# A change to a kernel

A Trainium2 kernel in raw Bass. Each change is traced through the code before it is run; then its result is given, and at the end why.

## The inputs

From the reference program:

~~~python
D_MODEL = 1024
BATCH = 1
SEQ = 512
DEPTH = 2
DEC_BATCH = 1
DEC_SEQ = 32
PAST_LEN = 1024
CHUNK = 64
HEAD_DIM = 64
A_HEADS = D_MODEL // 256
A_V_DIM = 2 * HEAD_DIM
A_WIDTH = A_HEADS * A_V_DIM
R_HEADS = D_MODEL // 256
R_KEY_DIM = HEAD_DIM
R_V_DIM = HEAD_DIM
R_WIDTH = R_HEADS * R_V_DIM
C_WIDTH = D_MODEL // 4
CONV_WIDTH = 31
MIX_WIDTH = A_WIDTH + R_WIDTH + C_WIDTH
_IN_COLS = [A_HEADS * 2 * HEAD_DIM, A_HEADS * 2 * HEAD_DIM, A_WIDTH,
            R_HEADS * R_KEY_DIM, R_HEADS * R_KEY_DIM, R_WIDTH, R_WIDTH, 2 * C_WIDTH]
IN_WIDTH = sum(_IN_COLS)
IN_SPLITS = [sum(_IN_COLS[:i + 1]) for i in range(len(_IN_COLS) - 1)]
N_BUCKETS = 32
MAX_DISTANCE = 128
Q_BLOCK = 128
ROPE_BASE = 10000.0
N_EXPERTS = 16
N_GROUPS = 4
EXPERTS_PER_GROUP = N_EXPERTS // N_GROUPS
TOP_K = 2
D_EXPERT = 512
PLE_DIM = 256
ALPHA = (2 * DEPTH) ** 0.25
BETA = (8 * DEPTH) ** -0.25
LN_EPS = 1e-5
NEG_INF = -1e30
kernel_name = "hybrid_streaming_encoder_step"
~~~

The reference program's inputs, by name, type and shape:

~~~text
x_prompt: float32 [1, 512, 1024]
x_sample: float32 [1, 32, 1024]
p_prompt: float32 [2, 1, 512, 256]
p_sample: float32 [2, 1, 32, 256]
cache_k: float32 [2, 1, 1024, 4, 128]
cache_v: float32 [2, 1, 1024, 4, 128]
state_ret: float32 [2, 1, 4, 64, 64]
state_conv: float32 [2, 1, 30, 256]
ln_emb_g: float32 [1024]
ln_emb_b: float32 [1024]
rel_bias: float32 [32, 4]
w_router: float32 [1024, 16]
b_router: float32 [16]
w_in: float32 [2, 1024, 3072]
lam_q1: float32 [2, 64]
lam_k1: float32 [2, 64]
lam_q2: float32 [2, 64]
lam_k2: float32 [2, 64]
subln_g: float32 [2, 128]
dw_w: float32 [2, 31, 256]
dw_b: float32 [2, 256]
conv_ln_g: float32 [2, 256]
conv_ln_b: float32 [2, 256]
w_out: float32 [2, 1024, 1024]
ln1_g: float32 [2, 1024]
ln1_b: float32 [2, 1024]
w_exp_gate: float32 [2, 16, 1024, 512]
w_exp_up: float32 [2, 16, 1024, 512]
w_exp_down: float32 [2, 16, 512, 1024]
ln2_g: float32 [2, 1024]
ln2_b: float32 [2, 1024]
w_ple_gate: float32 [2, 1024, 1024]
b_ple_gate: float32 [2, 1024]
w_ple_proj: float32 [2, 256, 1024]
~~~

## The kernel

This version passes the check below. Parts that the changes do not touch are left out, as marked.

~~~python
from contextlib import ExitStack
import numpy as np
import concourse.bass as bass
from concourse import mybir
F32 = mybir.dt.float32
I32 = mybir.dt.int32
BF16 = mybir.dt.bfloat16
ALU = mybir.AluOpType
ACT = mybir.ActivationFunctionType
X = mybir.AxisListType.X
P = 128
D = 1024
# ... lines 13 to 15 left out
TILES = 5
# ... lines 17 to 23 left out
NE = 16
# ... lines 25 to 31 left out
HALFROWS = 64
MAXTILE = (2 * TOK - NE) // HALFROWS + NE
MAXROUND = -(-MAXTILE // 2)
MINROUND = -(-(-(-2 * TOK // HALFROWS)) // 2)
# ... lines 36 to 49 left out
def span(t):
    return slice(t * P, t * P + ROWS[t])
# ... lines 52 to 57 left out
def bank_plan():
# ... lines 59 to 85 left out
    where, used = {}, [0] * 8
    n, held = 7, False
    for key in keys + late:
# ... lines 89 to 95 left out
        if key is not None:
            where[key] = (b, used[b])
# ... lines 98 to 100 left out
    return where, used
# ... lines 102 to 105 left out
BEFORE_BLOCKS = len(UNITS)
UNITS += [("pg", n, k) for n in range(2) for k in range(2)]
UNIT_AT = {u: (n % SLOTS, n // SLOTS) for n, u in enumerate(UNITS)}
SLOT_USES = len(UNITS) // SLOTS
assert len(UNITS) % SLOTS == 0
BLOCK_UNITS = [("gate", 0), ("gate", 1), ("up", 0), ("up", 1), ("down", 0), ("down", 1)]
BLOCK_SLOT = {u: (BEFORE_BLOCKS + n) % SLOTS for n, u in enumerate(BLOCK_UNITS)}
UNIT_ROOM = {u: n for n, u in enumerate(BLOCK_UNITS)}
ROOTS = ["conv"] + [("att", i) for i in range(4)] + ["ret", "samp"]
ROOTS += [("ln1", t) for t in MIX_ORDER] + [("ln2", t) for t in range(TILES)]
ROOT_AT = {k: n for n, k in enumerate(ROOTS)}
TURNS = [(rows, t) for rows in ("conv", "ret") for t in range(TILES)]
UNITS_ATT = [(i, h) for i in range(4) for h in range(H)]
# ... lines 119 to 125 stand in the diff
    large = 8 + (np.log(nf / np.float32(8)) / np.float32(np.log(16.0)) * np.float32(8)).astype(np.int32)
    bucket = np.where(rel > 0, 16, 0) + np.where(n < 8, n, np.minimum(large, 15))
    c["bucket"] = (bucket[None, :] == np.arange(32)[:, None]).astype(np.float32)
    pos = np.zeros((P, TILES))
    for t in range(TILES):
        pos[:, t] = np.arange(P) + (t * P if t < 4 else PAST)
    freq = 1.0 / (np.float32(10000.0) ** np.linspace(0.0, 1.0, 32, dtype=np.float32))
    ang = (pos.astype(np.float32)[:, :, None] * freq.astype(np.float32)).astype(np.float32)
    c["rot"] = np.stack([np.cos(ang.astype(np.float64)), np.sin(ang.astype(np.float64))], 1).astype(np.float32)
    lg = np.log1p(-np.exp2(-5.0 - np.arange(H)))
    i = np.arange(P)
    m = np.zeros((P, 2, 2, P))
    for h in range(H):
        d = i[None, :] - i[:, None]
        m[:, h % 2, h // 2, :] = np.where(d >= 0, np.exp(np.maximum(d, 0) * lg[h]), 0.0) * HD ** -0.5
    c["decay"] = m.astype(np.float32)
    r = np.zeros((P, 4, 4))
    for h in range(H):
        r[:, 0, (h % 2) * 2 + h // 2] = np.exp((i + 1) * lg[h])
        r[:, 1, h] = np.exp((P - 1 - i) * lg[h]) * HD ** -0.5
        r[:DEC, 2, h] = np.exp((DEC - 1 - i[:DEC]) * lg[h]) * HD ** -0.5
        r[HD * (h % 2):HD * (h % 2) + HD, 3, h // 2] = np.exp(P * lg[h])
        r[HD * (h % 2):HD * (h % 2) + HD, 3, 2 + h // 2] = np.exp(DEC * lg[h])
# ... lines 149 to 155 stand in the diff
    li = np.array([0.8 - 0.6 * np.exp(-0.3 * l) for l in range(DEPTH)])
    c["lam0"] = np.stack([li, 1.0 - li], 1).astype(np.float32)
    return c
def encoder_step(nc, a, o, c):
    ctx = ExitStack()
    with ctx:
        def sb(name, shape, dt=F32):
            return ctx.enter_context(nc.sbuf_tensor(name, list(shape), dt))
        def sem(name):
            return ctx.enter_context(nc.semaphore(name))
        psum = ctx.enter_context(nc.psum_tensor("psum", [P, 8, 512], F32))
        bank = [psum[:, i, :] for i in range(8)]
        ring = sb("ring", [P, SLOTS, 4, 512])
# ... lines 169 to 172 left out
        region = sb("region", [P, 23552])
        def part(at, *shape):
            n = int(np.prod(shape))
# ... lines 176 to 220 left out
        assert at <= H * TOK + 4096
        yg, at = part(H * TOK + 4096, 4, 2 * D)
        yg = yg.rearrange("p b (n d) -> p b n d", n=2)
        assert at == after_back
        wp, at = part(H * TOK + 8192, 2, D)
        prow, at = part(at, TILES, PLE)
        assert at <= after_back
        plp, at = part(after_back, TILES, D)
        lnp1, _ = part(after_back, 2, D)
        ye_at = at
        ye, at = part(at, D)
        pleT, _ = part(ye_at, 2, TOK)
# ... lines 233 to 239 stand in the diff
        hits, _ = part(512, 2 * TILES, MAXROUND)
        marks = region[:, 672:832].bitcast(BF16).rearrange("p (i n) -> p i n", i=2 * TILES)
        hot = region[:, 1536:2176].bitcast(BF16).rearrange("p (i n) -> p i n", i=2 * TILES)
        at = 2 * D
        b_rows, at = part(at, 3, 512)
        boh, at = part(at, NREL)
        relb, at = part(at, H)
        assert at <= zero_at
        zero, _ = part(zero_at, D)
        ident = sb("ident", [P, P])
# ... lines 250 to 261 stand in the diff
        lamv = sb("lamv", [P, 4, HD])
        lam0 = sb("lam0", [P, 2])
        subg = sb("subg", [P, VD])
        clnp = sb("clnp", [P, 2, CH])
        hw = sb("hw", [HD, CH])
        hwT = sb("hwT", [P, 2, HD])
        rst = sb("rst", [P, 7, 2, HD])
        tails = sb("tails", [CW - 1, 4, P])
        half = sb("half", [P, 20])
        rq = sb("rq", [P, 20])
        rr = sb("rr", [P, 20])
        cst = sb("conv_st", [P, TILES, 6])
# ... lines 274 to 283 left out
        gsel = sb("gsel", [P, 2, TILES])
        cumf = sb("cumf", [1, 2])
        ints = sb("ints", [P, 32], I32)
# ... lines 287 to 297 left out
        free = [sem(f"bank_free{i}") for i in range(8)]
# ... lines 299 to 304 left out
        consts_in = sem("consts_in")
# ... lines 306 to 319 left out
        seated = sem("seated")
# ... lines 321 to 378 left out
        rt_max = sem("router_max")
        picked = sem("picked")
        assigned = sem("assigned")
# ... lines 382 to 407 left out
        def use(key):
            return WHERE[key][0]
        def B(key):
            return bank[WHERE[key][0]]
# ... lines 412 to 423 left out
        def _(sp_):
            e = sp_
            def hold(signal, count):
                e.wait_ge(signal, count)
                e.sem_inc(sp_pass, 1)
# ... lines 429 to 458 left out
            for l in range(DEPTH):
# ... lines 460 to 467 left out
                        hold(*released(l, UNITS[n - SLOTS]))
                    if u[0] == "in":
                        src = one(w_in[:, L, u[2], :, u[1], :])
                    elif u[0] == "wo":
                        src = one(w_out[:, L, u[2], :, u[1], :])
                    elif u[0] == "pg":
                        src = one(w_pg[:, L, u[2], :, u[1], :])
                    else:
                        src = one((ck if u[0] == "ck" else cv)[:, L, u[1], :, :])
                    e.dma_start(slot(u), src).then_inc(w_full[UNIT_AT[u][0]], 16)
                for u in UNITS[:2]:
                    unit(u)
# ... lines 480 to 487 stand in the diff
                hold(ring_free, l + 1)
                e.wait_ge(hw_zero, 1)
                e.dma_start(hw[0:CW - 1, :], a["state_conv"][L, 0].rearrange("l t c -> (l t) c")).then_inc(hw_in, 16)
                e.dma_start(hw[32:32 + CW, :], a["dw_w"][L].rearrange("l t c -> (l t) c")).then_inc(hw_in, 16)
                e.dma_start(hw[HD - 1:HD, :], a["dw_b"][L]).then_inc(hw_in, 16)
                for u in UNITS[2:6]:
                    unit(u)
                for n, name in enumerate(("lam_q1", "lam_k1", "lam_q2", "lam_k2")):
                    e.dma_start(lamv[:, n, :], a[name][L].to_broadcast([P, HD])).then_inc(small_in, 16)
                e.dma_start(lam0[:], c["lam0"][L].to_broadcast([P, 2])).then_inc(small_in, 16)
                e.dma_start(subg[:], a["subln_g"][L].to_broadcast([P, VD])).then_inc(small_in, 16)
                e.dma_start(clnp[:, 0, :], a["conv_ln_g"][L].to_broadcast([P, CH])).then_inc(small_in, 16)
                e.dma_start(clnp[:, 1, :], a["conv_ln_b"][L].to_broadcast([P, CH])).then_inc(small_in, 16)
# ... lines 501 to 509 left out
                for t in range(TILES):
                    key = ("in", 2, t)
                    hold(free[use(key)], taken(l, key) + 1 + 1)
# ... lines 513 to 516 left out
                for t in range(TILES):
                    key = ("ktok", t)
                    hold(free[use(key)], taken(l, key) + 1 + 1)
# ... lines 520 to 537 left out
                def early(name, n, lane):
                    s = BLOCK_SLOT[(name, n)]
                    if lane == 0:
                        e.dma_start(ring[:, s, :, :], weights(name, n, bass.ds(l * NE, 1))).then_inc(b_full[s], 16)
                    else:
                        e.dma_start(back[:, UNIT_ROOM[(name, n)], :, :], weights(name, n, bass.ds(l * NE + NE - 1, 1))).then_inc(z_full[s], 16)
# ... lines 544 to 546 left out
                e.dma_start(lnp1[:, 0, :], a["ln1_g"][L].to_broadcast([P, D])).then_inc(ln1p_in, 16)
                e.dma_start(lnp1[:, 1, :], a["ln1_b"][L].to_broadcast([P, D])).then_inc(ln1p_in, 16)
# ... lines 549 to 576 left out
                def part_of(name, k):
                    front = bass.ds(l * NE + entry(0, k, 0, NE - 1), 1)
                    last = bass.ds(l * NE + entry(1, k, 0, NE - 1), 1)
# ... lines 580 to 599 left out
                e.dma_start(lnp[:, 0, :], a["ln2_g"][L].to_broadcast([P, D])).then_inc(ln2p_in, 16)
                e.dma_start(lnp[:, 1, :], a["ln2_b"][L].to_broadcast([P, D])).then_inc(ln2p_in, 16)
                e.dma_start(bple, a["b_ple_gate"][L].to_broadcast([P, D])).then_inc(ln2p_in, 16)
# ... lines 603 to 620 left out
        def _(pl):
# ... lines 622 to 626 left out
            pl.memset(ones[:], 1.0)
            pl.memset(hw[:], 0.0).then_inc(hw_zero, 1)
            pl.memset(zero, 0.0).then_inc(zeroed, 1)
            pl.iota(iota[:], [[1, P]], base=0, channel_multiplier=0, allow_small_or_imprecise_dtypes=True)
            pl.iota(token[:, 0, :].rearrange("p (n t) -> p n t", n=2), [[0, 2], [1, TILES]], base=0, channel_multiplier=0, allow_small_or_imprecise_dtypes=True)
            pl.iota(token[:, 1, :], [[0, 2 * TILES]], base=0, channel_multiplier=1, allow_small_or_imprecise_dtypes=True).then_inc(token_ready, 1)
# ... lines 633 to 644 left out
            with pl.Fori(0, DEPTH) as l:
# ... lines 646 to 650 left out
                pl.sem_inc(pool_pass, 1)
# ... lines 652 to 659 left out
                pl.sem_inc(pool_pass, 1)
                rows_at(slots[:, 0:1])
                pl.wait_ge(routed, l + 1)
                pl.sem_inc(pool_pass, 1)
                base = pl.value_load(ctl[0:1, 0:1], min_val=0, max_val=MAXROUND * (DEPTH - 1))
                mid = pl.value_load(ctl[0:1, 1:2], min_val=MINROUND - 1, max_val=MAXROUND - 1)
                with pl.Fori(0, mid) as k:
                    pl.wait_ge(xe_turned, base + k + 1 + 1)
                    pl.sem_inc(pool_pass, 1)
                    rows_of(k + 1)
                pl.wait_ge(y_out, 16 * (base + mid + 1) + 1)
                pl.sem_inc(pool_pass, 1)
                for t in range(TILES):
                    if t == 4:
                        root(root_no(l, ("ln2", 0)), 1)
                        pl.wait_ge(yg_used, TILES * l + 1)
                        pl.sem_inc(pool_pass, 1)
# ... lines 677 to 687 left out
        def sample_sum(pe, out, chunks, rows, weights):
            pe.sem_inc(pe_pass, 1)
            for kc in chunks:
                for c in range(4):
                    m = pe.matmul(out[DEC * c:DEC * c + DEC, 0:P], rows(kc), weights(kc)[:, c * P:(c + 1) * P], start=kc == 0, stop=kc == KC - 1)
            return m
        @block.tensor
        def _(pe):
            def room(l, key):
                b = use(key)
                pe.wait_ge(free[b], taken(l, key) + 1)
            def turned(l, key):
                pe.wait_ge(free[use(key)], taken(l, key) + 1 + 1)
            def turn_tile(l, name, ready, t):
                pe.wait_ge(ready, TILES * l + (MIX_AT[t] if name == "x1" else t) + 1)
                for s in range(2):
                    key = (name, t, s)
                    room(l, key)
                    if t == 4:
                        pe.sem_inc(pe_pass, 1)
# ... lines 708 to 718 left out
            with pe.Fori(0, DEPTH) as l:
                turn_tile(l, "x0", x_ready, 0)
                for t in range(TILES):
# ... lines 722 to 724 left out
                    room(l, key)
                    if t == 4:
                        m = sample_sum(pe, B(key), range(KC), lambda kc: xT[:, kc, SEQ:TOK], lambda kc: slot(("in", 2, kc // 4))[:, kc % 4, :])
                        m.then_inc(full[use(key)], 1)
                        break
                    for kc in range(KC):
                        u = ("in", 2, kc // 4)
                        if t == 0 and kc % 4 == 0:
                            pe.wait_ge(w_full[UNIT_AT[u][0]], 16 * (loads(l, u) + 1))
                        m = pe.matmul(B(key)[0:ROWS[t], :], xT[:, kc, span(t)], slot(u)[:, kc % 4, :], start=kc == 0, stop=kc == KC - 1)
                        if kc == KC - 1:
                            m.then_inc(full[use(key)], 1)
# ... lines 737 to 743 stand in the diff
                    m = pe.transpose(B(("hw",))[:, s * HD:(s + 1) * HD], hw[:, s * P:(s + 1) * P], ident[0:HD, 0:HD])
                m.then_inc(full[use(("hw",))], 1)
                for g in (5, 0, 1):
                    units = [("in", g, 0), ("in", g, 1)]
                    for n, b in enumerate(FEATURE_BLOCKS[g]):
                        for half in range(2):
                            room(l, ("in", g, b, half))
                        for kc in range(KC):
                            if n == 0 and kc % 4 == 0:
                                pe.wait_ge(w_full[UNIT_AT[units[kc // 4]][0]], 16 * (loads(l, units[kc // 4]) + 1))
                            w = slot(units[kc // 4])[:, kc % 4, b * P:(b + 1) * P]
                            for half in range(2):
# ... lines 756 to 783 left out
                for u in range(ATT_STEPS):
                    if u < n_att:
# ... lines 786 to 789 left out
                        for m2 in range(2):
                            r = slice(HD * m2, HD * m2 + HD)
# ... lines 792 to 834 left out
                for t in range(TILES):
# ... lines 836 to 839 left out
                    if t == 4:
                        pe.sem_inc(pe_pass, 1)
# ... lines 842 to 857 left out
                for t in range(TILES):
                    for b in range(2):
# ... lines 860 to 863 left out
                        if t == 4:
                            pe.sem_inc(pe_pass, 1)
                        for q in range(2):
                            r = slice(HD * b, HD * b + HD)
# ... lines 868 to 871 left out
                for t in range(TILES):
                    state = t if t < 4 else 5
                    for b in range(2):
                        key = ("rc", t, b)
                        room(l, key)
                        r = slice(HD * b, HD * b + HD)
                        if t == 4:
                            pe.sem_inc(pe_pass, 1)
# ... lines 880 to 885 left out
                    if t == 4:
                        pe.sem_inc(pe_pass, 1)
# ... lines 888 to 893 left out
                for h in range(H):
# ... lines 895 to 903 left out
                    hs = slice(DEC * h, DEC * h + DEC)
                    for n in range(2):
                        pe.wait_ge(ck_done[n], H * l + h + 1)
                        pe.sem_inc(pe_pass, 1)
                        for m2 in range(2):
                            r = slice(HD * m2, HD * m2 + HD)
                            pe.matmul(bank[2 * m2 + n][hs, :], qT[r, h, SEQ:TOK], kcT[r, h % 2, n * 512:(n + 1) * 512], start=True, stop=True)
                    for m2 in range(2):
                        r = slice(HD * m2, HD * m2 + HD)
# ... lines 913 to 915 left out
                for n, (rows, t) in enumerate(TURNS):
                    if rows == "ret" and t == 0:
# ... lines 918 to 922 left out
                    src = rqk if rows == "ret" else c_tok
                    if t == 4:
                        pe.sem_inc(pe_pass, 1)
# ... lines 926 to 928 left out
                def logits(t):
# ... lines 930 to 934 left out
                    pe.sem_inc(pe_pass, 1)
                    for kc in range(KC):
                        m = pe.matmul(B(key)[0:ROWS[t], NE * t:NE * t + NE], xT[:, kc, span(t)], w_rt[:, kc, :], start=kc == 0, stop=kc == KC - 1)
# ... lines 938 to 966 left out
                for h in range(H):
                    hs = slice(DEC * h, DEC * h + DEC)
# ... lines 969 to 982 left out
                def turn_prow(t):
                    key = ("pT", t)
                    room(l, key)
                    if t == 4:
                        pe.sem_inc(pe_pass, 1)
# ... lines 988 to 1009 left out
                product(3, 1)
                turn_tile(l, "x1", x1_ready, 2)
                pe.wait_ge(ple_in, 16 * 3 * (l + 1))
                for t in range(TILES):
                    turn_prow(t)
                logits(2)
                project(0)
                turn_tile(l, "x1", x1_ready, 3)
                logits(3)
                project(1)
                project(2)
                pe.wait_ge(assigned, l + 1)
# ... lines 1022 to 1030 stand in the diff
                room(l, key)
                for i in range(2 * TILES):
                    if i % TILES == 0:
                        pe.wait_ge(seated, 2 * l + i // TILES + 1)
                    m = pe.matmul(B(key)[:, 0:2 * MAXROUND], hot[:, i, :], marks[:, i, :], start=i == 0, stop=i == 2 * TILES - 1)
                m.then_inc(full[use(key)], 1)
                project(TILES - 1)
                turned(l, ("rank",))
                turned(l, ("seat",))
                turned(l, ("pp", 4, 1))
                pe.wait_ge(routed, l + 1)
                pe.sem_inc(pe_pass, 1)
                base = pe.value_load(ctl[0:1, 0:1], min_val=0, max_val=MAXROUND * (DEPTH - 1))
                mid = pe.value_load(ctl[0:1, 1:2], min_val=MINROUND - 1, max_val=MAXROUND - 1)
                front, last = slice(0, HALFROWS), slice(HALFROWS, P)
# ... lines 1046 to 1054 left out
                def into_expert(k, name, b, used, read, done):
                    pe.wait_ge(used, base + k + 1)
                    for kc in range(KC):
                        u = (name, kc // 4)
                        if kc % 4 == 0:
# ... lines 1060 to 1062 left out
                            pe.sem_inc(pe_pass, 1)
# ... lines 1064 to 1077 left out
                def down(k):
                    pe.wait_ge(hT_done, 2 * (base + k + 1))
                    pe.wait_ge(ye_done, 2 * (base + k) + 1)
                    for n in range(2):
                        u = ("down", n)
                        here(k, *u)
                        pe.sem_inc(pe_pass, 1)
# ... lines 1085 to 1122 left out
                pe.sem_inc(ring_free, 1)
        def values(sc, l, i):
# ... lines 1125 to 1128 left out
            for h in range(H):
                c = slice(h * VD, (h + 1) * VD)
# ... lines 1131 to 1142 left out
        def _(sc):
            def filled(l, key):
                sc.wait_ge(full[use(key)], taken(l, key) + 1)
            def take(l, key, dst, src, func=ACT.Copy):
                filled(l, key)
                sc.activation(dst, src, func).then_inc(free[use(key)], 1)
# ... lines 1149 to 1153 left out
            for signal in (*free, ring_free, out_k, out_c, o_done, silu_done, h_done, ye_done, y_out, gate_full, up_full, gate_read, up_read, *dn_full, xe_turned):
                sc.sem_inc(signal, 1)
# ... lines 1156 to 1161 left out
            with sc.Fori(0, DEPTH) as l:
                def values_out(t):
                    key = ("in", 2, t)
                    if t == 4:
                        filled(l, key)
                        quarters(sc, v_tok[0:DEC, 4, :], B(key)).then_inc(free[use(key)], 1)
                        return
                    take(l, key, v_tok[0:ROWS[t], t, :], B(key)[0:ROWS[t], :])
                for t in range(TILES):
                    for s in range(2):
                        key = ("x0", t, s)
                        take(l, key, xT[:, 4 * s:4 * s + 4, span(t)], quad(B(key), ROWS[t]))
# ... lines 1174 to 1183 left out
                for b in range(4):
                    for half in range(2):
                        key = ("in", 0, b, half)
                        take(l, key, qT[:, b, half * HALF:(half + 1) * HALF], B(key)[:, 0:HALF])
                for t in range(TILES):
                    key = ("ktok", t)
                    take(l, key, k_tok[0:ROWS[t], t, :], B(key)[0:ROWS[t], :])
                for t in range(TILES):
                    key = ("convT", t)
                    filled(l, key)
                    sc.activation(c_tok[0:ROWS[t], t, :], B(key)[0:ROWS[t], 0:CH], ACT.Copy).then_inc(free[use(key)], 1)
                    sc.drain()
                    sc.sem_inc(c_copied, 1)
# ... lines 1197 to 1200 left out
                for u in range(ATT_STEPS):
# ... lines 1202 to 1223 left out
                    if u >= 7 and (u - 7) % 4 == 0:
                        values(sc, l, (u - 7) // 4)
                    if u >= 10 and (u - 10) % 4 == 0:
                        rows_in((u - 10) // 4)
                values(sc, l, 3)
                for t in range(TILES):
                    key = ("rqkT", t)
                    take(l, key, rqkT[:, :, span(t)], quad(B(key), ROWS[t]))
# ... lines 1232 to 1242 left out
                for n, (rows, t) in enumerate(TURNS):
                    r, f = ROWS[t], 4 if rows == "ret" else 6
# ... lines 1245 to 1256 left out
                def sample_out(name, n):
                    key = (name, 4, n)
                    filled(l, key)
                    quarters(sc, ye[0:DEC, n * 512:(n + 1) * 512], B(key)).then_inc(free[use(key)], 1)
                    sc.drain()
                    sc.sem_inc(sample_ready, 1)
                def x1_turned(t):
                    for s in range(2):
                        key = ("x1", t, s)
                        take(l, key, xT[:, 4 * s:4 * s + 4, span(t)], quad(B(key), ROWS[t]))
                    sc.dma_start(xd[t * P:t * P + ROWS[t], :], x[0:ROWS[t], t, :]).then_inc(x1_out, 16)
                def projected(t):
                    for n in range(2):
                        key = ("pp", t, n)
                        take(l, key, plp[0:ROWS[t], PLP_AT[t], n * 512:(n + 1) * 512], B(key)[0:ROWS[t], :])
# ... lines 1272 to 1275 left out
                for t in range(TILES):
                    key = ("pT", t)
                    r = ROWS[t]
                    take(l, key, pleT[:, :, span(t)], B(key)[:, 0:2 * r].rearrange("p (s r) -> p s r", s=2))
                projected(0)
                x1_turned(MIX_ORDER[-1])
                sc.wait_ge(rt_max, l + 1)
                sc.activation(rt[:, 3, :], rt[:, 1, :], ACT.Exp).then_inc(rt_exp, 1)
# ... lines 1284 to 1286 left out
                sc.sem_inc(sc_pass, 1)
# ... lines 1288 to 1314 left out
                for t in range(TILES):
                    for s in range(2):
                        key = ("x2", t, s)
                        take(l, key, xT[:, 4 * s:4 * s + 4, span(t)], quad(B(key), ROWS[t]))
# ... lines 1319 to 1325 left out
        def _(ve):
# ... lines 1327 to 1340 left out
            def norm(number, t, ready, lnp, first=False):
                r = ROWS[t]
                ve.drain()
                for n in range(2):
                    ve.bn_stats(st[0:r, n, :], x[0:r, t, n * 512:(n + 1) * 512])
                ve.drain()
                ve.bn_aggr(mv[0:r, t, :], st[0:r, :, :].rearrange("p a b -> p (a b)"))
                ve.drain()
                ve.tensor_scalar(rq[0:r, 0:1], mv[0:r, t, 1:2], EPS, None, ALU.add).then_inc(root_ask, 1)
                ve.wait_ge(root_got, number + 1)
                if first:
                    ve.wait_ge(embp_in, 32)
                ve.scalar_tensor_tensor(x[0:r, t, :], x[0:r, t, :], mv[0:r, t, 0:1], lnp[0:r, 0, :], ALU.subtract, ALU.mult)
                ve.drain()
                ve.scalar_tensor_tensor(x[0:r, t, :], x[0:r, t, :], rr[0:r, 0:1], lnp[0:r, 1, :], ALU.mult, ALU.add).then_inc(ready, 1)
# ... lines 1356 to 1362 stand in the diff
                ve.memset(token[2 * DEC:P, :, at:at + 1], 0.0)
            ve.memset(who[:, 0, 0:1], 0.0)
            ve.memset(who[:, 1, 0:1], float(NE - 1))
            ve.memset(rst[:, 0, :, :], 0.0)
            ve.wait_ge(hw_zero, 1)
            for t in range(TILES):
                ve.wait_ge(emb_in[t], 16)
                norm(t, t, x_ready, emb_lnp, t == 0)
            ve.wait_ge(bias_in, 16 * (1 + H))
            ve.memset(bias_p[0:CHUNK, :, 512 - CHUNK:512], NEG)
            with ve.Fori(0, DEPTH) as l:
                n_att = len(UNITS_ATT)
                def free_after(m, key):
                    m.then_inc(free[use(key)], 1)
                key = ("hw",)
                filled(l, key)
                ve.tensor_copy(hwT[:], B(key)[:, 0:2 * HD].rearrange("p (s r) -> p s r", s=2)).then_inc(free[use(key)], 1)
# ... lines 1380 to 1382 left out
                for s in range(2):
                    for half in range(2):
# ... lines 1385 to 1392 left out
                        m.then_inc(free[use(key)], 1)
                        ve.sem_inc(free[use(("in", 5, 2 + s, half))], 1)
# ... lines 1395 to 1412 left out
                ve.tensor_reduce(lam[:, 0:2], lt, X, ALU.add).then_inc(lam_ask, 1)
# ... lines 1414 to 1416 left out
                ve.tensor_tensor(lam[:, 0:1], lam[:, 3:4], lam[:, 2:3], ALU.subtract)
                ve.drain()
                ve.tensor_tensor(lam[:, 0:1], lam[:, 0:1], lam0[:, 0:1], ALU.subtract)
                convolve(len(taps))
                for b in range(4):
                    for half in range(2):
                        key = ("in", 1, b, half)
                        filled(l, key)
                        ve.tensor_copy(kT[:, b, half * HALF:(half + 1) * HALF], B(key)[:, 0:HALF]).then_inc(free[use(key)], 1)
# ... lines 1426 to 1428 left out
                ve.tensor_copy(tails[:].rearrange("p a b -> p (a b)"), B(key)[0:CW - 1, :]).then_inc(free[use(key)], 1)
                ve.drain()
                ve.sem_inc(tail_done, 1)
                rtmp = region[:, conv_at + 1280:conv_at + 1792]
                def rotate(t):
# ... lines 1434 to 1437 left out
                    cos = rot[0:r, 0, t, :].unsqueeze(1).to_broadcast([r, 8, 32])
                    sin = rot[0:r, 1, t, :].unsqueeze(1).to_broadcast([r, 8, 32])
# ... lines 1440 to 1446 left out
                    ve.tensor_tensor(ov[:, :, 0, :], ov[:, :, 0, :], ta, ALU.subtract)
                    ve.tensor_tensor(ov[:, :, 1, :], ov[:, :, 1, :], tb, ALU.add).then_inc(rot_done, 1)
                    ve.drain()
                    kd = rdec[0:r, 1 if t < 4 else 2, :].unsqueeze(2).to_broadcast([r, H, HD])
# ... lines 1451 to 1454 left out
                def conv_norm(step):
# ... lines 1456 to 1458 left out
                    for t in range(TILES):
# ... lines 1460 to 1463 left out
                        elif step == 2:
                            ve.scalar_tensor_tensor(c_tok[0:r, t, :], c_tok[0:r, t, :], mv[0:r, t, 0:1], clnp[0:r, 0, :], ALU.subtract, ALU.mult)
# ... lines 1466 to 1471 left out
                def combine(w):
                    nk = (UNITS_ATT[w][0] + 1) * P
                    ve.wait_ge(p_exp, n_att * l + w + 1)
                    ve.reciprocal(pw[:, w % 3, :], psm[:, w % 3, :])
# ... lines 1476 to 1480 left out
                def norm_rows(i):
                    root_of(root_no(l, ("att", i)), sq4[:], 4, 1.0 / VD, (sq_done, 4 * l + i + 1))
                    ov = o_tok[:, i % 2, :].rearrange("p (h d) -> p h d", h=H)
                    ve.tensor_tensor(ov, ov, rr[:, 0:4].unsqueeze(2).to_broadcast([P, H, VD]), ALU.mult)
                    ve.drain()
                    ve.tensor_tensor(ov, ov, subg[:].unsqueeze(1).to_broadcast([P, H, VD]), ALU.mult).then_inc(o_done, 1)
                ve.wait_ge(y_zeroed, 16 * (MAXROUND - MINROUND))
                for u in range(n_att + 1):
                    if u < n_att:
# ... lines 1490 to 1492 left out
                        ve.scalar_tensor_tensor(pbuf[:, u % 3, :, 0:nk], psum[:, 0:2, 0:nk], HD ** -0.5,
                                                bias_p[:, h, 512 - nk:512].unsqueeze(1).to_broadcast([P, 2, nk]), ALU.mult, ALU.add).then_inc(s_used, 1)
                        ve.drain()
                        ve.tensor_reduce(nmax[:, u % 3, :], pbuf[:, u % 3, :, 0:nk], X, ALU.max, negate=True).then_inc(s_max, 1)
# ... lines 1497 to 1507 left out
                for t in range(4):
                    for q in range(2):
                        at = P * t + HD * q
                        m = ve.scalar_tensor_tensor(rst[:, t + 1, q, :], rst[:, t, q, :], rdec[:, 3, q:q + 1], B(("kv", 0))[:, at:at + HD], ALU.mult, ALU.add)
                    if t == 3:
                        m.then_inc(free[use(("kv", 0))], 1)
                    ve.drain()
                filled(l, ("kv", 1))
                for q in range(2):
                    m = ve.scalar_tensor_tensor(rst[:, 6, q, :], rst[:, 5, q, :], rdec[:, 3, 2 + q:3 + q], B(("kv", 1))[:, HD * q:HD * q + HD], ALU.mult, ALU.add)
                m.then_inc(free[use(("kv", 1))], 1)
                ve.drain()
                ve.sem_inc(r_done, 1)
                for t in range(TILES):
                    for b in range(2):
# ... lines 1523 to 1525 left out
                        ve.tensor_tensor(inner[0:r, t, 2 * b:2 * b + 2, 0:r], B(key)[0:r, 0:2 * P].rearrange("p (q i) -> p q i", q=2)[:, :, 0:r],
                                         decay[0:r, b, :, 0:r], ALU.mult).then_inc(free[use(key)], 1)
                    ve.drain()
                    ve.sem_inc(inner_done, 1)
                for t in range(TILES):
                    r = ROWS[t]
                    ov = rqk[0:r, t, 0:CH].rearrange("p (q b d) -> p q b d", q=2, b=2)
                    for b in range(2):
                        key = ("rc", t, b)
                        filled(l, key)
                        qd = rdec[0:r, 0, 2 * b:2 * b + 2].unsqueeze(2).to_broadcast([r, 2, HD])
                        ve.tensor_tensor(ov[:, :, b, :], B(key)[0:r, 0:2 * HD].rearrange("p (q d) -> p q d", q=2), qd, ALU.mult).then_inc(free[use(key)], 1)
# ... lines 1538 to 1540 left out
                    ve.tensor_tensor(rqk[0:r, t, 0:CH], rqk[0:r, t, 0:CH], B(key)[0:r, 0:CH], ALU.add).then_inc(free[use(key)], 1)
# ... lines 1542 to 1544 left out
                    ve.tensor_reduce(ss[0:r, t, :], rqk[0:r, t, CH:512].rearrange("p (h d) -> p h d", h=H), X, ALU.add)
                root_of(root_no(l, "ret"), ss[:].rearrange("p t h -> p (t h)"), 20, 1.0 / HD)
                ve.wait_ge(rg_done, l + 1)
                for t in range(TILES):
                    r = ROWS[t]
                    oh = rqk[0:r, t, 0:CH].rearrange("p (h d) -> p h d", h=H)
                    ve.tensor_tensor(oh, oh, rr[0:r, 4 * t:4 * t + 4].unsqueeze(2).to_broadcast([r, H, HD]), ALU.mult)
# ... lines 1552 to 1559 left out
                ve.tensor_reduce(nmax[:, 0, :], sp, X, ALU.max, negate=True).then_inc(ss_max, 1)
                ve.wait_ge(ss_exp, l + 1)
                ve.reciprocal(pw[:, 0, :], psm[:, 0, :])
# ... lines 1563 to 1574 left out
                ve.tensor_reduce(sq4[:, 0:1], so[:, 1, :], X, ALU.add)
# ... lines 1576 to 1578 left out
                for t in MIX_ORDER:
                    r = ROWS[t]
                    for n in range(2):
# ... lines 1582 to 1588 left out
                        ve.scalar_tensor_tensor(xs, xs, ALPHA, B(key)[0:r, :], ALU.mult, ALU.add).then_inc(free[use(key)], 1)
                    norm(root_no(l, ("ln1", t)), t, x1_ready, lnp1)
                ve.wait_ge(ple_in, 16 * 3 * (l + 1))
                def R(i, a=0, b=80):
                    return rt[:, i, a:b]
                def by(ap, n):
                    return ap.rearrange("p (g e) -> p g e", e=n)
                def over(ap, n):
                    return ap.unsqueeze(2).to_broadcast([ap.shape[0], ap.shape[1], n])
                def tt(out, p, q, op):
                    m = ve.tensor_tensor(out, p, q, op)
                    ve.drain()
                    return m
# ... lines 1602 to 1659 stand in the diff
                ve.tensor_copy(R(18, 16, 32), ints[:, 0:NE])
                ve.drain()
                ve.tensor_tensor_scan(R(18, 48, 64), ones[:, 0:NE], R(18, 16, 32), 0.0, ALU.mult, ALU.add)
                ve.drain()
# ... lines 1664 to 1677 stand in the diff
                ve.drain()
                ve.tensor_scalar(ints[:, 10:20], ints[:, 0:10], 6, None, ALU.arith_shift_right)
                ve.tensor_scalar(ints[:, 20:30], ints[:, 0:10], HALFROWS - 1, None, ALU.bitwise_and)
                ve.drain()
                ve.tensor_copy(tile_of, ints[:, 10:20])
                ve.tensor_copy(row_of, ints[:, 20:30])
                ve.drain()
                ve.tensor_scalar(back_of, tile_of, -1.0, R(12, 40, 41), ALU.mult, ALU.add)
                ve.drain()
                ve.tensor_tensor(lane_of, tile_of, back_of, ALU.is_gt)
                ve.tensor_tensor(round_of, tile_of, back_of, ALU.min)
                ve.drain()
                ve.scalar_tensor_tensor(row_of, lane_of, float(HALFROWS), row_of, ALU.mult, ALU.add)
                ve.tensor_tensor(hits, iota[:, 0:MAXROUND].unsqueeze(1).to_broadcast([P, 2 * TILES, MAXROUND]), over(round_of, MAXROUND), ALU.is_equal)
                ve.drain()
# ... lines 1693 to 1707 stand in the diff
                ve.drain()
                ve.tensor_scalar(ints[0:1, 30:31], ints[0:1, 30:31], 1, None, ALU.arith_shift_right)
                ve.drain()
                ve.tensor_copy(cumf[0:1, 1:2], ints[0:1, 30:31])
                seat = rt[0:1, 9, 0:2 * MAXROUND].rearrange("p (a b) -> p a b", a=2)
                ve.tensor_copy(seat[:, 0, :], rounds[:, 0, :])
                ve.drain()
                ve.tensor_scalar(seat[:, 1, :], rounds[:, 1, :], tiles, cumf[0:1, 1:2], ALU.add, ALU.max)
                ve.drain()
                bb = region[0:1, 0:2 * MAXROUND * NE].rearrange("p (a b) -> p a b", b=NE)
                tt(bb, over(rt[0:1, 9, 0:2 * MAXROUND], NE), rt[0:1, 18, 48:64].unsqueeze(1).to_broadcast([1, 2 * MAXROUND, NE]), ALU.is_ge)
                red(rt[0:1, 23, 0:2 * MAXROUND], bb, ALU.add)
                ve.tensor_scalar(who[:, :, 1:1 + MAXROUND], rt[0:1, 23, 0:2 * MAXROUND].rearrange("p (a b) -> p a b", a=2), float(NE - 1), None, ALU.min)
# ... lines 1721 to 1729 left out
                ve.sem_inc(ve_pass, 1)
# ... lines 1731 to 1758 left out
                def gate_add(t):
                    r = ROWS[t]
                    ve.drain()
                    for n in range(2):
                        key = ("pg", t, n)
                        c = slice(n * 512, (n + 1) * 512)
# ... lines 1765 to 1771 left out
                        ve.sem_inc(pg_sum, 1)
                        if t < 4:
                            ve.sem_inc(free[use(key)], 1)
                    for n in range(2):
                        c = slice(n * 512, (n + 1) * 512)
# ... lines 1777 to 1781 left out
                for t in range(TILES):
                    r = ROWS[t]
                    b = t % 4
                    for n in range(2):
                        ve.wait_ge(yg_full[b][n], 16 * (l * (2 if b == 0 else 1) + t // 4 + 1))
                        m = ve.scalar_tensor_tensor(x[0:r, t, :], yg[0:r, b, n, :], gsel[0:r, n, t:t + 1], x[0:r, t, :], ALU.mult, ALU.add)
# ... lines 1788 to 1795 left out
_INS = ["x_prompt", "x_sample", "p_prompt", "p_sample", "cache_k", "cache_v", "state_ret", "state_conv",
        "ln_emb_g", "ln_emb_b", "rel_bias", "w_router", "b_router", "w_in", "lam_q1", "lam_k1", "lam_q2", "lam_k2",
# ... lines 1798 to 1804 left out
def kernel(**inputs):
# ... lines 1806 to 1810 left out
    arrays, ins, outs, consts = {}, {}, {}, {}
    for name in _INS:
        v = _np.ascontiguousarray(inputs[name])
        arrays[f"in_{name}_dram"] = v
        ins[name] = nc.dram_tensor(f"in_{name}_dram", v.shape, _mybir.dt.from_np(v.dtype), kind="ExternalInput").ap()
    for name, v in constants().items():
        v = _np.ascontiguousarray(v)
        arrays[f"const_{name}_dram"] = v
        consts[name] = nc.dram_tensor(f"const_{name}_dram", v.shape, _mybir.dt.from_np(v.dtype), kind="ExternalInput").ap()
    for name, shape in _OUTS:
        outs[name] = nc.dram_tensor(f"out_{name}_dram", shape, _mybir.dt.float32, kind="ExternalOutput").ap()
    encoder_step(nc, ins, outs, consts)
    r = _run(nc, [arrays], core_ids=[0])
    return tuple(r.results[0][f"out_{name}_dram"] for name, _ in _OUTS)
~~~

## The check

Each version is built for the chip and then run in the instruction-level simulator with its race detector on. The run must end, and the outputs must be finite and agree with the reference within bounds. A version can fail by a data race, a semaphore race, a deadlock, NaN or inf, wrong values, a read of memory that it has not written, or a refusal by the build. The simulator fills memory that was never written with NaN and refuses most reads of bytes that still belong to an earlier tile.

## Change 1, to the kernel above

~~~diff
--- before.py
+++ after.py
@@ -119,7 +119,6 @@
 def constants():
     c = {}
     c["ident"] = np.eye(P, dtype=np.float32)
-    c["before"] = np.triu(np.ones((P, P)), 1).astype(np.float32)
     rel = np.arange(NREL) - REL0
     n = np.abs(rel)
     nf = np.maximum(n, 1).astype(np.float32)
@@ -149,7 +148,7 @@
     c["rdec"] = r.astype(np.float32)
     r = np.arange(MAXROUND)
     c["rounds"] = np.stack([r, -1 - r])[None].astype(np.float32)
-    c["first"] = np.broadcast_to(np.array([4, 3, 2, 1.0]), (P, 4)).astype(np.float32)
+    c["tie"] = np.broadcast_to(np.where(np.arange(4)[None, :] < np.arange(4)[:, None], 0.0, 1e-30).reshape(16), (P, 16)).astype(np.float32)
     v = np.ones((P, TILES))
     v[DEC:, 4] = 0
     c["valid"] = v.astype(np.float32)
@@ -233,7 +232,7 @@
         at = ye_at + 2 * TOK
         rt, at = part(at, 24, 80)
         assert at <= 23552, at
-        before_tile = rt[:, 19:21, :].rearrange("p a b -> p (a b)")[:, 0:NE * (TILES + 1)]
+        chosen = rt[:, 0, 0:NE * TILES // 2].bitcast(BF16)
         flat = xT[:].rearrange("p c t -> p (c t)")
         xe = flat[:, 0:D]
         xeT = flat[:, D:2 * D].rearrange("p (c r) -> p c r", c=KC)
@@ -250,12 +249,14 @@
         iota = sb("iota", [P, P])
         token = sb("token", [P, 2, 2 * TILES])
         rounds = sb("rounds", [1, 2, MAXROUND])
-        before = sb("before", [P, P])
+        before = sb("before", [P, P], BF16)
+        all_one = sb("all_one", [P, P], BF16)
+        iota_row = sb("iota_row", [P, P], BF16)
         ones = sb("ones", [P, P])
         rot = sb("rot", [P, 2, TILES, 32])
         decay = sb("decay", [P, 2, 2, P])
         rdec = sb("rdec", [P, 4, 4])
-        first = sb("first", [P, 4])
+        tie = sb("tie", [P, 16])
         valid = sb("valid", [P, TILES])
         w_rt = sb("w_rt", [P, KC, NE])
         b_rt = sb("b_rt", [P, NE])
@@ -480,8 +481,8 @@
                 if l == 0:
                     for t in range(1, TILES):
                         embed(t)
-                    consts = [(rot[:], c["rot"]), (before[:], c["before"]), (decay[:], c["decay"]), (rdec[:], c["rdec"]),
-                              (first[:], c["first"]), (valid[:], c["valid"]), (rounds[:], c["rounds"]), (w_rt[:], a["w_router"].rearrange("(c p) e -> p c e", p=P)),
+                    consts = [(rot[:], c["rot"]), (decay[:], c["decay"]), (rdec[:], c["rdec"]),
+                              (tie[:], c["tie"]), (valid[:], c["valid"]), (rounds[:], c["rounds"]), (w_rt[:], a["w_router"].rearrange("(c p) e -> p c e", p=P)),
                               (b_rt[:], a["b_router"].partition_broadcast(P))]
                     for dst, src in consts:
                         e.dma_start(dst, src).then_inc(consts_in, 16)
@@ -737,7 +738,7 @@
                         elif kc == 5 and t + 1 < TILES:
                             turn_tile(l, "x0", x_ready, t + 1)
                 pe.wait_ge(hw_in, 48 * (l + 1))
-                pe.wait_ge(consts_in, 16 * 9)
+                pe.wait_ge(consts_in, 16 * 8)
                 room(l, ("hw",))
                 pe.sem_inc(pe_pass, 1)
                 for s in range(2):
@@ -1022,9 +1023,10 @@
                 key = ("rank",)
                 room(l, key)
                 n = NE * TILES
-                pe.matmul(B(key)[:, 0:n], before[:], rt[:, 0, :], start=True, stop=False)
-                pe.matmul(B(key)[:, 0:n], ones[:], before_tile[:, 0:n], start=False, stop=True)
-                m = pe.matmul(B(key)[:, n:n + NE], ones[:], before_tile[:, n:n + NE], start=True, stop=True)
+                for d in range(1, TILES + 1):
+                    pe.matmul(B(key)[:, NE * d:n + NE], all_one[:], chosen[:, 0:n + NE - NE * d], start=d == 1, stop=False)
+                pe.matmul(B(key)[:, NE:n], before[:], chosen[:, NE:n], start=False, stop=True)
+                m = pe.matmul(B(key)[:, 0:NE], before[:], chosen[:, 0:NE], start=True, stop=True)
                 m.then_inc(full[use(key)], 1)
                 project(3)
                 key = ("seat",)
@@ -1356,7 +1358,10 @@
             ve.memset(ss[:], 1.0)
             ve.memset(mv[:], 1.0)
             ve.memset(cumf[:], 0.0)
+            ve.memset(all_one[:], 1.0)
             ve.wait_ge(token_ready, 1)
+            ve.tensor_copy(iota_row[:], iota[:])
+            ve.tensor_scalar(before[:], iota[:], token[:, 1, 0:1], None, ALU.is_gt)
             for n in range(2):
                 at = TILES * n + TILES - 1
                 ve.memset(token[DEC:2 * DEC, :, at:at + 1], 0.0)
@@ -1602,58 +1607,40 @@
                 def red(out, p, op):
                     ve.tensor_reduce(out, p, X, op)
                     ve.drain()
-                def one_hot(values, best, cand, top, out, n):
-                    tt(by(cand, 4), by(values, 4), over(best, 4), ALU.is_equal)
-                    tt(by(cand, 4), by(cand, 4), first[:].unsqueeze(1).to_broadcast([P, n, 4]), ALU.mult)
-                    red(top, by(cand, 4), ALU.max)
-                    tt(by(out, 4), by(cand, 4), over(top, 4), ALU.is_equal)
+                def ahead(values, out, work, n):
+                    work = work.rearrange("p (g j i) -> p g j i", j=4, i=4)
+                    tt(work, by(values, 4).unsqueeze(2).to_broadcast([P, n, 4, 4]), by(values, 4).unsqueeze(3).to_broadcast([P, n, 4, 4]), ALU.subtract)
+                    tt(work, work, tie[:].rearrange("p (j i) -> p j i", i=4).unsqueeze(1).to_broadcast([P, n, 4, 4]), ALU.is_ge)
+                    red(by(out, 4), work, ALU.add)
+                def rows(i, n):
+                    return rt[:, i:i + n, :].rearrange("p a b -> p (a b)")
+                def take(out, n, group):
+                    return ve.scalar_tensor_tensor(by(out, 4), by(R(9), 4), n, over(group, 4), ALU.is_lt if n == 1.5 else ALU.is_equal, ALU.mult)
                 ve.memset(R(1, 64, 80), 0.0)
                 ve.drain()
                 key = ("logit",)
                 filled(l, key)
                 ve.tensor_tensor(by(R(1, 0, 64), NE), by(B(key)[:, 0:64], NE), b_rt[:].unsqueeze(1).to_broadcast([P, 4, NE]), ALU.add)
                 ve.tensor_tensor(rt[0:DEC, 1, 64:80], B(key)[0:DEC, 64:80], b_rt[0:DEC, :], ALU.add).then_inc(free[use(key)], 1)
-                ve.memset(before_tile[:, 0:NE], 0.0)
-                ve.drain()
-                red(R(2, 0, 5), by(R(1), NE), ALU.max)
-                ve.tensor_tensor(by(R(1), NE), by(R(1), NE), over(R(2, 0, 5), NE), ALU.subtract).then_inc(rt_max, 1)
+                ve.drain()
+                red(R(22, 0, 5), by(R(1), NE), ALU.max)
+                ve.tensor_tensor(by(R(2), NE), by(R(1), NE), over(R(22, 0, 5), NE), ALU.subtract).then_inc(rt_max, 1)
+                ahead(R(1), R(9), rows(5, 4), 20)
                 ve.wait_ge(rt_exp, l + 1)
-                red(R(2, 5, 10), by(R(3), NE), ALU.add)
-                ve.reciprocal(R(2, 10, 15), R(2, 5, 10))
-                ve.drain()
-                tt(by(R(4), NE), by(R(3), NE), over(R(2, 10, 15), NE), ALU.mult)
-                red(R(5, 0, 20), by(R(4), 4), ALU.max)
-                one_hot(R(4), R(5, 0, 20), R(6), R(5, 20, 40), R(7), 20)
-                ve.scalar_tensor_tensor(R(8), R(7), -4.0, R(4), ALU.mult, ALU.add)
-                ve.drain()
-                red(R(5, 40, 60), by(R(8), 4), ALU.max)
-                one_hot(R(8), R(5, 40, 60), R(9), R(5, 60, 80), R(10), 20)
-                tt(R(11, 0, 20), R(5, 0, 20), R(5, 40, 60), ALU.add)
-                red(R(12, 0, 5), by(R(11, 0, 20), 4), ALU.max)
-                one_hot(R(11, 0, 20), R(12, 0, 5), R(11, 20, 40), R(12, 5, 10), R(13, 0, 20), 5)
-                tt(by(R(13, 20, 40), 4), by(R(13, 0, 20), 4), over(valid[:], 4), ALU.mult)
-                tt(by(R(14), 4), by(R(7), 4), over(R(13, 20, 40), 4), ALU.mult)
-                tt(by(R(15), 4), by(R(10), 4), over(R(13, 20, 40), 4), ALU.mult)
-                tt(R(0), R(14), R(15), ALU.add)
-                for t in range(TILES):
-                    m = ve.tensor_tensor(before_tile[:, NE * (t + 1):NE * (t + 2)], before_tile[:, NE * t:NE * (t + 1)], R(0, NE * t, NE * (t + 1)), ALU.add)
-                    if t < TILES - 1:
-                        ve.drain()
-                m.then_inc(assigned, 1)
-                ve.tensor_tensor(R(16, 0, 20), R(5, 0, 20), R(13, 0, 20), ALU.mult)
-                tt(R(16, 20, 40), R(5, 40, 60), R(13, 0, 20), ALU.mult)
-                red(R(12, 10, 20), by(R(16, 0, 40), 4), ALU.add)
-                tt(R(12, 20, 25), R(12, 10, 15), R(12, 15, 20), ALU.add)
-                ve.reciprocal(R(12, 25, 30), R(12, 20, 25))
-                ve.drain()
-                for n in range(2):
-                    ve.tensor_tensor(gsel[:, n, :], R(12, 10 + 5 * n, 15 + 5 * n), R(12, 25, 30), ALU.mult)
+                ve.scalar_tensor_tensor(R(10), R(9), 1.5, R(3), ALU.is_lt, ALU.mult)
+                ve.drain()
+                red(R(11, 0, 20), by(R(10), 4), ALU.add)
+                ahead(R(11, 0, 20), R(11, 20, 40), R(4), 5)
+                ve.scalar_tensor_tensor(by(R(13, 0, 20), 4), by(R(11, 20, 40), 4), 0.0, over(valid[:], 4), ALU.is_equal, ALU.mult)
+                ve.drain()
+                take(chosen, 1.5, R(13, 0, 20)).then_inc(assigned, 1)
+                take(R(14), 0.0, R(13, 0, 20))
+                take(R(15), 1.0, R(13, 0, 20))
+                ve.drain()
+                tt(rt[:, 5:7, :], rt[:, 14:16, :], R(3).unsqueeze(1).to_broadcast([P, 2, 80]), ALU.mult)
                 key = ("rank",)
                 filled(l, key)
-                ve.tensor_copy(R(17), B(key)[:, 0:80])
-                ve.tensor_copy(R(18, 0, 16), B(key)[:, 80:96]).then_inc(free[use(key)], 1)
-                ve.drain()
-                ve.tensor_scalar(ints[:, 0:NE], R(18, 0, 16), float(HALFROWS - 1), None, ALU.add)
+                ve.tensor_scalar(ints[:, 0:NE], B(key)[:, 80:96], float(HALFROWS - 1), None, ALU.add)
                 ve.drain()
                 ve.tensor_scalar(ints[:, 0:NE], ints[:, 0:NE], 6, None, ALU.arith_shift_right)
                 ve.drain()
@@ -1664,14 +1651,10 @@
                 ve.tensor_tensor(R(18, 32, 48), R(18, 48, 64), R(18, 16, 32), ALU.subtract)
                 ve.tensor_scalar(R(12, 40, 41), R(18, 63, 64), -1.0, None, ALU.add)
                 ve.drain()
-                ve.scalar_tensor_tensor(by(R(17), NE), R(18, 32, 48).unsqueeze(1).to_broadcast([P, TILES, NE]), float(HALFROWS), by(R(17), NE), ALU.mult, ALU.add)
-                ve.drain()
-                for n in range(2):
-                    ve.tensor_tensor(R(22 + n), R(14 + n), R(17), ALU.mult)
-                ve.drain()
-                for n in range(2):
-                    ve.tensor_reduce(R(12, 30 + TILES * n, 30 + TILES * (n + 1)), by(R(22 + n), NE), X, ALU.add)
-                ve.drain()
+                ve.scalar_tensor_tensor(by(R(17), NE), R(18, 32, 48).unsqueeze(1).to_broadcast([P, TILES, NE]), float(HALFROWS), by(B(key)[:, 0:80], NE), ALU.mult, ALU.add).then_inc(free[use(key)], 1)
+                ve.drain()
+                tt(rt[:, 22:24, :], rt[:, 14:16, :], R(17).unsqueeze(1).to_broadcast([P, 2, 80]), ALU.mult)
+                red(R(12, 30, 40), by(rows(22, 2), NE), ALU.add)
                 tile_of, back_of = R(16, 0, 10), R(16, 10, 20)
                 round_of, lane_of, row_of = R(16, 20, 30), R(16, 30, 40), R(16, 40, 50)
                 ve.tensor_copy(ints[:, 0:10], R(12, 30, 40))
@@ -1693,15 +1676,18 @@
                 for n in range(2):
                     ve.tensor_tensor(marks[:, :, n * MAXROUND:(n + 1) * MAXROUND], hits, over(token[:, n, :], MAXROUND), ALU.mult)
                 for n in range(2):
-                    h = slice(TILES * n, TILES * (n + 1))
-                    ve.tensor_tensor(hot[:, h, :], iota[:].unsqueeze(1).to_broadcast([P, TILES, P]), over(row_of[:, h], P), ALU.is_equal)
-                    ve.drain()
-                    ve.sem_inc(seated, 1)
+                    for i in range(TILES * n, TILES * (n + 1)):
+                        m = ve.tensor_scalar(hot[:, i, :], iota_row[:], row_of[:, i:i + 1], None, ALU.is_equal)
+                    m.then_inc(seated, 1)
+                red(R(12, 10, 20), by(rows(5, 2), NE), ALU.add)
+                tt(R(12, 20, 25), R(12, 10, 15), R(12, 15, 20), ALU.add)
+                ve.reciprocal(R(12, 25, 30), R(12, 20, 25))
                 key = ("seat",)
                 filled(l, key)
                 ve.tensor_copy(R(1, 0, 2 * MAXROUND), B(key)[:, 0:2 * MAXROUND]).then_inc(free[use(key)], 1)
                 ve.drain()
                 ve.scalar_tensor_tensor(slots[:], R(1, 0, MAXROUND), float(P), R(1, MAXROUND, 2 * MAXROUND), ALU.mult, ALU.add).then_inc(picked, 1)
+                ve.tensor_tensor(gsel[:], R(12, 10, 20).rearrange("p (n t) -> p n t", n=2), R(12, 25, 30).unsqueeze(1).to_broadcast([P, 2, TILES]), ALU.mult)
                 ve.scalar_tensor_tensor(idx[:].rearrange("p n t -> p (n t)"), round_of, float(P), row_of, ALU.mult, ALU.add)
                 tiles = rt[0:1, 18, 63:64]
                 ve.tensor_scalar(ints[0:1, 30:31], tiles, 1.0, None, ALU.add)
~~~

### Trace

1. The hunks in order.
- Constants: `before` leaves DRAM; `first` becomes `tie` [P,16].
- `before_tile` is dropped. `chosen` is the first 40 words of `rt` row 0 read as 80 BF16.
- SBUF: `before` becomes BF16; `all_one`, `iota_row` (BF16) and `tie` are new.
- Sync list: 8 DMAs instead of 9. PE: `consts_in` wait of 16*8.
- PE rank: five shifted `all_one` products plus two `before` products.
- VE prologue: builds `all_one`, `iota_row`, `before`.
- VE router: rank by pairwise comparison, new masks, PSUM read directly, `gsel` moved late, `seated` attached to the last `hot` write.

2. Constants count. The list holds rot, decay, rdec, tie, valid, rounds, w_rt, b_rt: 8 DMAs, 128 increments, and the wait is 128. VE reads `tie` only after `filled(l, ("hw",))`, whose transposes follow that wait on PE. The count closes. Growth is 256 + 48 bytes per partition, small; the total cannot be formed from the printed lines.

3. Does the built `before` match the old one? `iota[p,j]` = j and `token[p,1,0]` = p, so `is_gt` gives 1 where j > p, which is `triu(...,1)`. The later token memsets touch columns 4 and 9 only, never column 0. VE waits for `token_ready`, carried by the last iota, after `iota[:]`; each Q7 core works its queue in order, so that completion covers the earlier iota. PE reads `before` and `all_one` long after `x_ready`, which comes behind several VE drains. 0..127 is exact in BF16.

4. Rank product, n=80. d=1: bank columns 16:96 (80) take `chosen[0:80]`. d=3: 48:96 (48) take `chosen[0:48]`. d=5: 80:96 take `chosen[0:16]`. So column tile t sums tiles 0..t-1, and 80:96 sums all five. Then `before` adds columns 16:80, and columns 0:16 get their own start=True product. Does that last start destroy the others? The Trainium skill's PSUM page says `first_mm` clears bits and not data over the bank, and nothing accumulates afterwards. Columns 80:96 never see stop=True; the same page gives `last_mm` no observable effect. Both operands are BF16, so the dtypes agree, and 0/1 sums are exact in fp32.

5. `ahead(R(1), R(9), rows(5,4), 20)`: the work area is 4*80 = 320 = 20*16 words. work[g,j,i] = v_i - v_j. `tie` is 0 where i<j and 1e-30 otherwise, so i=j counts 0, equal earlier entries count 1, and the sum over i is the rank of j with the lower index winning. The operands have three free dims, which fit the three-dimensional patterns of tensor_tensor. `tt` and `red` drain between dependent ops. For groups, R(4) has 80 = 5*16 words.

6. ScalarE still runs `sc.activation(rt[:, 3, :], rt[:, 1, :], ACT.Exp)`, while the max-subtracted logits now go to R(2). Is this a wrong value? R(3) becomes exp(logit), scaled per token against the old one. Group order and p1/(p1+p2) do not change under that factor, so for moderate logits the result is the same. R(1) is drained before `rt_max`, and VE only reads it until after `rt_exp`. No race; R(2) is simply unused.

7. Masks. `R(10)` keeps the two leading exps, `R(11,0,20)` sums them per group, and R(11,20,40) is the group rank. R(13,0,20) = (rank == 0) * `valid`. `chosen`, R(14), R(15) are [P,20,4] products with it. `assigned` is attached to the instruction that writes `chosen`, so PE reads landed data. All 80 BF16 are written.

8. PSUM read. `ints` takes `B(key)[:, 80:96]` + 63 directly, and R(17) reads 0:80 as its only PSUM input, with `free` attached there, the last reader in FIFO order. PE cannot refill the bank before that, and VE waits on no PE work in between, so there is no cycle. rows(22,2) reduces to [P,10], matching R(12,30,40) with n major.

9. `seated`. The last of five `hot` writes carries the increment instead of drain plus sem_inc. ScalarE/VectorE queues are strict FIFO and the increment fires on completion. Two writes covered by one increment on the later also appear in `rotate` (`rot_done`), and marks lie ahead of it on the same queue. PE waits 2l+1 and 2l+2; the loop gives two increments per layer. `row_of` is drained before it is used as scalar. Closed.

10. Gate weights: what does the denominator hold on every partition? Rows 5,6 = R(14..15)*R(3), with R(14), R(15) built from the valid-masked R(13,0,20). `v[DEC:, 4] = 0`: for tile 4, partitions 32..127, R(13) is 0, so both rows are 0. Then R(12,14) = R(12,19) = 0 and R(12,24) = 0.
`ve.reciprocal(R(12, 25, 30), R(12, 20, 25))` runs over all 128 partitions, so column 29 becomes 1/0 = inf on 96 partitions. Then `gsel[:]` = R(12,10,20) * R(12,25,30) gives 0 * inf = NaN in gsel[32:128, :, 4].

11. Did the old code meet this? It used the unmasked R(13,0,20) for R(16) and kept the valid mask in R(13,20,40), so its denominator there was a positive probability sum. The removed split is what kept it finite.

12. Does the NaN reach an output? The consumer reads `gsel[0:r, n, t:t+1]` with r = ROWS[4], the 32 sample rows, so the printed use avoids it. The non-finite values arise on the way in layer 0, with certainty on every schedule. Their drain order is right: reciprocal, then the copy, then a drain before gsel.

13. Name check: `take` and `rows` are defined inside the VE function; no printed later VE line uses either in another sense. Omitted lines cannot be judged.

14. Weighing: ranks, masks, counts, waits and bank use hold. The one fault found is 1/0 followed by 0*inf on padding rows of tile 4, deterministic and in the first layer. The forecast is a non-finite intermediate; the remaining chance of passing is that only finite outputs matter, since the padding rows are not consumed.

Verdict before the run: it produces NaN or inf (chance of passing: 36 in 100).

### Result

The version produced NaN or inf.

~~~text
NonfiniteError: region has 192 nonfinite elements, 15%
~~~

## Trying a fix

Step 10 found it. The 192 nonfinite elements of `region` are infs in `R(12, 25, 30)`, column 29, on 96 partitions, read twice by the broadcast to [P, 2, TILES]: 192 of 1280 is 15%. The denominator needs a nonzero floor before `ve.reciprocal`; valid rows must keep their value.

~~~diff
--- before.py
+++ after.py
@@ -1681,5 +1681,6 @@
                     m.then_inc(seated, 1)
                 red(R(12, 10, 20), by(rows(5, 2), NE), ALU.add)
-                tt(R(12, 20, 25), R(12, 10, 15), R(12, 15, 20), ALU.add)
+                ve.scalar_tensor_tensor(R(12, 20, 25), R(12, 10, 15), 1e-30, R(12, 15, 20), ALU.max, ALU.add)
+                ve.drain()
                 ve.reciprocal(R(12, 25, 30), R(12, 20, 25))
                 key = ("seat",)
~~~

On padding rows the sum becomes 1e-30, its reciprocal is about 1e30, and zero times that is zero, so `gsel` is finite. On valid rows the leading exp lies far above the floor for moderate logits, so the weights keep their value. The explicit drain replaces the one inside `tt`; no count or space changes. What remains is a later fault that this one hid, for instance in the seats or the second layer. Chance of passing: 87 in 100.

The patched version passed the check.

The run confirms that the floored denominator keeps what the instructions read of `region` and `gsel` finite in the simulator; the patched version was not run on a chip. The patch cures the fault, adds no order and keeps the whole change. A real row whose leading exp lay below 1e-30 would lose its exact weight. A separate hazard, which this patch does not touch, is the Exp: it reads `rt[:, 1, :]`, now the raw logits, so a large logit could overflow it.

## Why change 1 failed

The rule is the check's: outputs and the values that most instructions read must be finite, padding rows included. Before the change these lines were protected because the denominator came from the unmasked `R(13, 0, 20)`, a positive sum on every partition, while the mask stood apart in `R(13, 20, 40)`. The printed consumer reads only `gsel[0:r, n, t:t+1]`, so by the code the NaN reaches no printed use and only the checker objects; this was not run on a chip.

The trace in hindsight. Step 10 decided it, and the run of the patched version bears it out. The check stopped at the inf that the `gsel` product reads; the NaN that the step places in `gsel[32:128, :, 4]` would be that product's result, and the message does not name `gsel`. Step 11 correctly names what protected the old code. Step 12's "r = ROWS[4], the 32 sample rows" rests on a left-out definition, though the sample length 32 supports it. The doubt of steps 12 and 14, whether unconsumed padding counts, is settled: the check failed on it. The doubts closed in steps 4, 6, 8 and 9 stand in the patched version too, which passes in the simulator; that settles nothing about a chip, nor about logits large enough to overflow the Exp of step 6.

To carry over. When a validity mask is moved ahead of a normalisation, compute the denominator on the masked padding rows; a reciprocal over all 128 partitions turns their zero sum into inf, and this check fails when an instruction reads that inf, even where no output uses those rows.
